# A change to a kernel

A Trainium2 kernel in Tile. Each change is traced through the code before it is run; then its result is given, and at the end why.

## The inputs

From the reference program:

~~~python
D_MODEL = 2048
BATCH = 1
SEQ = 256
DEPTH = 1
DEC_BATCH = 1
DEC_SEQ = 256
PAST_LEN = 128
MIX_WIDTH = D_MODEL
RWKV_WIDTH = MIX_WIDTH // 2
CONV_WIDTH = MIX_WIDTH - RWKV_WIDTH
HEAD_SIZE = 64
RWKV_HEADS = RWKV_WIDTH // HEAD_SIZE
CONV_TAPS = 3
DECAY_RANK = 64
AAA_RANK = 64
GATE_RANK = 160
RWKV_COLS = 3 * RWKV_WIDTH + 2 * DECAY_RANK + AAA_RANK + GATE_RANK
CONV_COLS = 3 * CONV_WIDTH
IN_COLS = RWKV_COLS + CONV_COLS
D_FF = -(-8 * D_MODEL // (3 * 256)) * 256
N_MOD = 6
RMS_EPS = 1e-6
LNX_EPS = 64e-5
kernel_name = "hymba_rwkv7_shortconv_adaln_encoder"
_first_inputs = setup_inputs
~~~

The reference program's inputs, by name, type and shape:

~~~text
x_prompt: float32 [1, 256, 2048]
x_sample: float32 [1, 256, 2048]
c_prompt: float32 [1, 2048]
c_sample: float32 [1, 2048]
w_ada: float32 [1, 2048, 12288]
b_ada: float32 [1, 12288]
norm1_g: float32 [1, 2048]
w_in: float32 [1, 2048, 6496]
mu_shift: float32 [1, 3424]
w0_decay: float32 [1, 2, 1024]
w2_decay: float32 [1, 2, 64, 1024]
a0: float32 [1, 1024]
a2: float32 [1, 64, 1024]
g2_gate: float32 [1, 160, 1024]
k_k: float32 [1, 1024]
k_a: float32 [1, 1024]
r_k: float32 [1, 16, 64]
lnx_g: float32 [1, 1024]
lnx_b: float32 [1, 1024]
conv_w: float32 [1, 3, 1024]
w_out: float32 [1, 2048, 2048]
norm2_g: float32 [1, 2048]
w_ffn_gate: float32 [1, 2048, 5632]
w_ffn_up: float32 [1, 2048, 5632]
w_ffn_down: float32 [1, 5632, 2048]
norm_f_g: float32 [2048]
~~~

## The kernel

This version passes the check below. Parts that the changes do not touch are left out, as marked.

~~~python
from collections import defaultdict
from contextlib import ExitStack
import heapq
import numpy as np
import concourse.bass as bass
import concourse.tile as tile
from concourse import mybir
from concourse._compat import with_exitstack
F32 = mybir.dt.float32
F32R = mybir.dt.float32r
AF = mybir.ActivationFunctionType
ALU = mybir.AluOpType
D = 2048
KT = D // 128
T = 512
TQ = 256
RW = 1024
NPAIR = 8
DFF = 5632
FT = DFF // 128
NCH = 4
FCH = FT // NCH
RMS_EPS = 1e-6
LNX_EPS = 64e-5
KAPPA = float(np.exp(-0.5))
G0 = 7
CLOCK_WINDOW, COLD, HOT = 3.413333, 0.4, 0.75
WINDOW, LEAST = 3.8, 0.45
LOOK, LOOK_PRIO = 0.15, 8
LAST_OUT, LAST_DOWN, FIRST_FFN = 4, 4, 4
ADA0 = ((0, 1), (1, 1)) + tuple((k, 2) for k in range(2, 14, 2)) + ((14, 1), (15, 1))
ADA_AT = ((0, 1, 2), (3, 4), (5,), (6,), (7,), (8,), (), ())
ADA_PE, ADA_LATE = (9, 10, 11), (12, 13, 14, 15)
P_MU, P_W0F, P_W0B, P_A0, P_KK, P_KA, P_RK, P_LG, P_LB = 0, 27, 35, 43, 51, 59, 67, 75, 83
P_CONV, P_N1, P_N2, P_NF, P_BADA, P_C = 91, 115, 131, 147, 163, 259
NP = 291
C_ID, C_STR, C_INC, C_I32, C_TWO, C_ONE, C_SEL, C_EVEN, C_ODD, C_UNIT, C_LO = (
    0, 128, 192, 256, 288, 352, 353, 355, 356, 357, 389)
NC = 391
class Slot:
    of = {}
    def __init__(self, name, pool, cols):
        self.name, self.pool, self.cols = name, pool, cols
        self.acc = []
        Slot.of[name] = self
        self.cur = self.base = None
        self.psum = name[0] == "b" and name[1:].isdigit()
class VT:
    def __init__(self, slot, dtype=F32, name=None):
        self.slot, self.dtype, self.name = slot, dtype, name or slot.name
        self.t = None
    def ap(self):
        if self.t is None:
            s = self.slot
            self.t = s.pool.tile([128, s.cols], self.dtype, tag=s.name, name=self.name, bufs=1)
        return self.t
    def v(self):
        return V(self, 0, 128, np.arange(self.slot.cols), ())
# ... lines 59 to 93 left out
    def __init__(self, vt, p0, p1, idx, ops):
        self.vt, self.p0, self.p1, self.idx, self.ops = vt, p0, p1, idx, ops
    def __getitem__(self, key):
        if not isinstance(key, tuple):
            key = (key,)
        a, b, _ = key[0].indices(self.p1 - self.p0)
        idx = self.idx[key[1:]] if len(key) > 1 else self.idx
        return V(self.vt, self.p0 + a, self.p0 + b, idx, self.ops + (("get", key),))
    def rearrange(self, pat, **kw):
        return V(self.vt, self.p0, self.p1, _rearr(self.idx, pat, kw), self.ops + (("rearrange", pat, kw),))
    def to_broadcast(self, shape):
        return V(self.vt, self.p0, self.p1, np.broadcast_to(self.idx, shape[1:]), self.ops + (("bc", shape),))
    def bitcast(self, dt):
        return V(self.vt, self.p0, self.p1, self.idx, self.ops + (("bit", dt),))
    def ap(self):
        t = self.vt.ap()
        for o in self.ops:
            if o[0] == "get":
                t = t[o[1]]
            elif o[0] == "rearrange":
                t = t.rearrange(o[1], **o[2])
            elif o[0] == "bc":
                t = t.to_broadcast(o[1])
            else:
                t = t.bitcast(o[1])
        return t
    def region(self):
        bits = np.zeros(self.vt.slot.cols, np.uint8)
        bits[self.idx.ravel()] = 1
        return self.vt, self.p0, self.p1, int.from_bytes(np.packbits(bits).tobytes(), "big")
class Scratch:
    def __init__(self, t):
        self.t, self.slot = t, Slot("dram", None, 1)
        self.slot.cur = self
    def view(self, fn, r0=0, r1=1):
        return ScratchView(self, fn, r0, r1)
class ScratchView:
    def __init__(self, s, fn, r0, r1):
        self.s, self.fn, self.r0, self.r1 = s, fn, r0, r1
    def ap(self):
        return self.fn(self.s.t)
    def region(self):
        return self.s, self.r0, self.r1, 1
def R(x):
    return x.ap() if isinstance(x, (V, ScratchView)) else x
class Program:
    SAME = {"pe": 0.0, "act": 0.145, "dve": 0.13, "pool": 0.12, "sp": 0.0}
    @classmethod
    def latency(cls, a, b):
        if a == b:
            return cls.SAME[a]
        return 0.18 if b == "pe" else 0.2 if a == "pe" else 0.13
    def __init__(self):
        self.nodes = []
        self.hold = None
    def add(self, eng, dur, fn, reads, writes, prio, table=None, nbytes=0, rows=1.0):
# ... lines 150 to 175 left out
    def schedule(self):
# ... lines 177 to 200 left out
        while done < n:
# ... lines 202 to 267 left out
            for j in succ[i]:
                ready_at[j] = max(ready_at[j], end + self.latency(e, nodes[j][0]))
                left[j] -= 1
                if left[j] == 0:
                    heapq.heappush(pend[nodes[j][0]], (ready_at[j], j))
        order.sort(key=lambda i: (start[i], i))
        self.makespan = max(start)
        self.start = start
        return order
TABLES = {AF.Exp: ("exp",), AF.Tanh: ("sig", "exp", "silu"), AF.Sigmoid: ("sig",), AF.Silu: ("silu",),
          AF.Sqrt: ("sqrt",)}
@with_exitstack
def hymba_layer_kernel(ctx: ExitStack, tc: tile.TileContext, xT, par, cst, w_ada0, w_ada1, w_in0, w_in1,
                       w_lora, w_out, w_gu0, w_gu1, w_down, yT):
    nc = tc.nc
    P = Program()
    add = P.add
    def pe(mms, prio, after=()):
        def price(m):
            cols, n = m[1].idx.size, m[3]
            if m[6]:
                return n / 2400.0 + 0.0133
            if cols > 64:
                return 0.124 if m[1].p1 - m[1].p0 <= 64 else max(0.218, n / 597.0)
            if cols > 32:
                return max(0.081, 0.0277 + n / 1200.0)
            return max(0.037, 0.0205 + n / 2400.0, min(0.056, 0.03 + n / 2400.0))
        cost = sum(price(m) for m in mms)
        rows = sum((1 if m[6] else 4) * m[3] / 2400.0 * (m[1].p1 - m[1].p0) * m[1].idx.size
                   for m in mms) / (16384 * cost)
        def fn():
            return [nc.tensor.matmul(R(out), lhsT=R(l), rhs=R(r), start=start, stop=stop)
                    for out, l, r, n, start, stop, one in mms]
        add("pe", cost, fn, [m[1] for m in mms] + [m[2] for m in mms] + list(after), [m[0] for m in mms], prio,
            table=mms[0][6],
            rows=rows)
    def mm(out, l, r, n, start=True, stop=True):
        return (out, l, r, n, start, stop, False)
    def tr(items, prio):
        def fn():
            return [nc.tensor.transpose(R(out), R(i), R(idn)) for out, i, idn in items]
        add("pe", (0.003 + items[0][0].idx.size / 1200.0) * len(items), fn,
            [i[1] for i in items] + [items[0][2]], [i[0] for i in items], prio)
    def held(out):
        return 0.1 * (out.p1 - out.p0 < 128)
    def act(out, in_, func, n, prio, scale=1.0, bias=0.0):
        ex = [x for x in (scale, bias) if isinstance(x, V)]
        add("act", (0.05 if in_.vt.slot.psum else 0.095) + n / 1200.0 + 0.09 * len(ex) + held(out),
            lambda: nc.scalar.activation(out=R(out), in_=R(in_), func=func, scale=R(scale), bias=R(bias)),
            [in_] + ex, [out], prio, table=TABLES.get(func))
    def acopy(out, in_, n, prio, scale=1.0):
        act(out, in_, AF.Copy, n, prio, scale=scale)
    def tt(out, a, b, op, n, prio, eng="dve"):
        e = nc.vector if eng == "dve" else nc.gpsimd
        add(eng, 0.07 + n / 960.0 + held(out) if eng == "dve" else 0.1 + n / 445.0,
            lambda: e.tensor_tensor(out=R(out), in0=R(a), in1=R(b), op=op), [a, b], [out], prio)
    def stt(out, a, s, b, op0, op1, n, prio, eng="dve"):
        e = nc.vector if eng == "dve" else nc.gpsimd
        add(eng, 0.07 + n / 960.0 + 0.06 * isinstance(s, V) if eng == "dve" else 0.1 + n / 720.0,
            lambda: e.scalar_tensor_tensor(out=R(out), in0=R(a), scalar=R(s), in1=R(b), op0=op0, op1=op1),
            [a, b, s], [out], prio)
    def ts(out, a, s1, op0, n, prio, s2=None, op1=None, fast=True, eng="dve"):
        e = nc.vector if eng == "dve" else nc.gpsimd
        def fn():
            if s2 is None:
                return e.tensor_scalar(out=R(out), in0=R(a), scalar1=R(s1), scalar2=None, op0=op0)
            return e.tensor_scalar(out=R(out), in0=R(a), scalar1=R(s1), scalar2=R(s2), op0=op0, op1=op1)
        cost = 0.07 + n / (1920.0 if fast else 960.0) if eng == "dve" else 0.1 + n * 0.0036
        cost += 0.06 * (isinstance(s1, V) + isinstance(s2, V)) + held(out)
        add(eng, cost, fn, [a, s1, s2], [out], prio)
    def recip(out, a, n, prio):
        add("dve", (0.08 if n < 64 else -0.06) + n / 120.0,
            lambda: nc.vector.reciprocal(out=R(out), in_=R(a)), [a], [out], prio)
    def scan(out, m, x, prio):
        add("dve", 1.13, lambda: nc.vector.tensor_tensor_scan(
            out=R(out), data0=R(m), data1=R(x), initial=0.0, op0=ALU.mult, op1=ALU.add), [m, x], [out], prio)
    def pset(out, val, n, prio):
        add("pool", 0.1 + n * 0.001, lambda: nc.gpsimd.memset(R(out), val), [], [out], prio)
    def dma(out, in_, nbytes, prio, eng="sp", after=()):
        e = nc.sync if eng == "sp" else nc.gpsimd
        cost = (0.65 if prio in (S_PRE, S_FIN) else 0.45) if eng == "sp" else 1.04
        add(eng, cost, lambda: e.dma_start(R(out), R(in_)), [in_, *after], [out], prio, nbytes=nbytes)
    def tr32(out, in_, n, prio):
        add("dve", 0.37 if n == 256 else 0.05 + n / 560.0, lambda: nc.vector.transpose(R(out), R(in_)), [in_], [out], prio)
    S_SPLIT, S_EVAC, S_CORE, S_FIN, S_PRE, S_MISC, S_ADA, S_MAIN = 0, 1, 2, 3, 4, 5, 8, 9
    S_HEAD, S_REV = 2, S_CORE
    cp = ctx.enter_context(tc.tile_pool(name="const", bufs=1))
    gp = ctx.enter_context(tc.tile_pool(name="arena", bufs=1))
    pp = ctx.enter_context(tc.tile_pool(name="banks", bufs=1, space=bass.MemoryType.PSUM))
    drp = ctx.enter_context(tc.tile_pool(name="dram", bufs=1, space=bass.MemoryType.DRAM))
    def const(name, cols, dt=F32):
        return VT(Slot(name, cp, cols), dt).v()
    cs = const("cs", NC)
    pm = const("pm", NP)
    md = const("md", 192).rearrange("p (a k q) -> p a k q", a=6, q=2)
    mue, muo, omu = const("mue", 27), const("muo", 27), const("omu", 27)
    oka = const("oka", 8)
# ... lines 365 to 370 left out
    asum = const("asum", 256)
    eLv, rs4 = const("eL", 16), const("rs4", 12)
    row_pre, row_fin, row_bon, row_mean = const("rowp", 64), const("rowf", 64), const("rowb", 128), const("rowm", 128)
    r1s = [Slot(f"r{i}", gp, 1024) for i in range(16)]
    gs = [Slot(f"g{i}", gp, 1040 if i == 14 else 1024) for i in range(24)]
    raws = [Slot(f"w{i}", gp, 1024) for i in range(3)]
    hls = [Slot(f"h{i}", gp, 1024) for i in range(4)]
    g = [VT(s).v() for s in gs]
    raw0 = [VT(s).v() for s in raws]
    hl = [VT(s, F32R).v() for s in hls]
    aw = VT(Slot("aw", gp, 1024)).v()
    aacc = VT(Slot("aacc", gp, 1024)).v()
    wide = {"aw": aw, "aacc": aacc}
    bank = [VT(Slot(f"b{i}", pp, 512)).v() for i in range(8)]
    low = hls[0:2] + raws + [Slot.of[n] for n in ("aw", "aacc")] + gs[20:24]
    for s in low + hls[2:4] + r1s + gs[0:20]:
        VT(s).ap()
    ident = cs[:, C_ID:C_ID + 128]
    mstr = cs[:, C_STR:C_STR + 64]
    minc = cs[:, C_INC:C_INC + 64]
    i32 = cs[:, C_I32:C_I32 + 32]
    two = [cs[:, C_TWO + 32 * j:C_TWO + 32 * j + 32] for j in range(2)]
    ones = cs[:, C_ONE:C_ONE + 1]
    unit = cs[:, C_UNIT:C_UNIT + 32]
    selq = cs[:, C_SEL:C_SEL + 2]
    def pcol(base, i):
        return pm[:, base + i:base + i + 1]
    def fwd(v):
        return v.rearrange("p (q t) -> p q t", q=2)
    def rev(v):
        return fwd(v)[:, :, ::-1]
    wcount = {"raw": 0, "hl": 0, "ada": 0}
    ada_ring = [g[i] for i in (13, 14, 15, 18, 19, 20)]
    def split(src, n, keep=None):
        h = hl[wcount["hl"] % len(hl)]
        if keep:
            h = keep.pop(0)
        else:
            wcount["hl"] += 1
        hi, lo = h[:, 0:n], h[:, 512:512 + n]
        acopy(hi, src, n, S_SPLIT)
        tt(lo, src, hi.bitcast(F32), ALU.subtract, n, S_SPLIT)
        return hi, lo
    def load(src, prio=S_EVAC, kind="raw", nbytes=1 << 19, cols=1024):
        ring = raw0 if kind == "raw" else ada_ring
        t = ring[wcount[kind] % len(ring)][:, 0:cols]
        wcount[kind] += 1
        dma(t, src, nbytes, prio)
        return t
    def products(hi, lo, ah, al, ps, first, last, done):
        n = ah.idx.size
        pe([(ps, hi, ah, n, first, False, True), (ps, hi, al, n, False, False, True),
            (ps, lo, ah, n, False, last, True)], S_MAIN)
        if done is not None:
            done()
    def stream(blocks, tiles, upto=None, at=None, prio=S_EVAC, keep=None):
        at = at if at is not None else {"i": 0}
        while at["i"] < (len(tiles) if upto is None else upto):
            i = at["i"]
            if i % 8 == 0:
                at["raw"] = load(blocks(i // 8), prio)
            if i % 4 == 0:
                c = 128 * (i % 8)
                at["hl"] = split(at["raw"][:, c:c + 512], 512, keep)
            w = slice(128 * (i % 4), 128 * (i % 4) + 128)
            products(at["hl"][0][:, w], at["hl"][1][:, w], *tiles[i])
            at["i"] += 1
    bctr = {"n": 0}
    def next_bank(n=2):
        bctr["n"] += 1
        return bank[bctr["n"] % n]
    def mtile(acts, ps, done, t0=0, t1=T):
        n = len(acts)
        return [(acts[k][:, t0:t1], acts[k][:, T + t0:T + t1], ps, k == 0, k == n - 1,
                 (lambda: done(ps)) if k == n - 1 else None) for k in range(n)]
    def rms(sqacc, ps, psb, out, rs, prio, w0=0, w1=4):
        n = w1 - w0
        pe([mm(ps[:, w:w + 1], sqacc[:, 128 * w:128 * w + 128], ones, 1) for w in range(w0, w1)], prio)
        var, r, t = (rs[:, 4 * i + w0:4 * i + w1] for i in range(3))
        ts(var, ps[:, w0:w1], RMS_EPS, ALU.add, n, prio, fast=False)
        act(r, var, AF.Sqrt, n, prio)
        recip(r, r, n, prio)
        newton(r, var, t, n, prio)
        pe([mm(psb[:, 128 * w:128 * w + 128], r[:, w - w0:w - w0 + 1].to_broadcast([128, 128]), ident, 128)
            for w in range(w0, w1)], prio)
        if out is not None:
            acopy(out, psb, T, prio)
    def newton(r, var, t, n, prio):
        tt(t, r, r, ALU.mult, n, prio)
        tt(t, t, var, ALU.mult, n, prio)
        ts(t, t, -0.5, ALU.mult, n, prio, 1.5, ALU.add)
        tt(r, r, t, ALU.mult, n, prio)
    def sumsq(x, tmp, acc, first, prio):
        n = x.idx.size
        if first:
            act(acc, x, AF.Square, n, prio)
        else:
            act(tmp, x, AF.Square, n, prio)
            tt(acc, acc, tmp, ALU.add, n, prio)
    dma(cs, cst, 512 * NC, S_SPLIT)
    dma(pm, par, 148992, S_SPLIT)
    pset(e_rms, RMS_EPS, 1, S_SPLIT)
    pset(e_lnx, LNX_EPS, 1, S_SPLIT)
    pset(cmask, 1.0, T, S_MISC)
    pset(cmask[:, ::64], 0.0, 8, S_MISC)
    cin = pm[:, P_C:P_C + 32].rearrange("p (k q) -> p k q", q=2)
    act(sil, cin, AF.Silu, 32, S_SPLIT)
    def spread_sil():
        pset(sil32, 0.0, 512, S_SPLIT)
        acopy(sil32[:, :, 0:2], sil, 32, S_SPLIT)
    spread_sil()
    mu = pm[:, P_MU:P_MU + 27]
    ts(mue, mu, cs[:, C_EVEN:C_EVEN + 1], ALU.mult, 27, S_MISC)
    ts(muo, mu, cs[:, C_ODD:C_ODD + 1], ALU.mult, 27, S_MISC)
    ts(omu, mu, -1.0, ALU.mult, 27, S_MISC, 1.0, ALU.add)
    ts(oka, pm[:, P_KA:P_KA + 8], -1.0, ALU.mult, 8, S_MISC, 1.0, ALU.add)
    ts(ba1[:, 0:16], pm[:, P_BADA + 16:P_BADA + 32], 1.0, ALU.add, 16, S_MISC)
    ts(ba1[:, 16:32], pm[:, P_BADA + 64:P_BADA + 80], 1.0, ALU.add, 16, S_MISC)
    hn = [VT(s, F32R).v() for s in r1s]
    xt = [g[k // 2][:, T * (k % 2):T * (k % 2) + T] for k in range(KT)]
    rst, sqa = g[8][:, 0:T], g[8][:, T:2 * T]
    accs = [bank[i] for i in (0, 1, 2, 3, 4, 5, 7)]
    def ada_mm(ps, ws, k0, prio):
        n = ws[0].idx.size
        pe([mm(ps[32 * i:32 * i + 32, 0:n], sil32[:, k0 + i, :], w, n, k0 == 0, k0 + 4 == KT)
            for i, w in enumerate(ws)], prio)
    def ada_sum(ps, ar, pt, n, prio):
        acopy(ar, ps[:, 0:n], n, prio)
        pe([mm(pt[32 * e:32 * e + 32, 2 * j:2 * j + 2], ar[:, 128 * j + 32 * e:128 * j + 32 * e + 32], selq, 2,
               j == 0, j == n // 128 - 1) for j in range(n // 128) for e in range(4)], prio)
    def ada_blocks(k0, nk):
        n = 256 * nk
        for kk in range(0, KT, 4):
            b = 4 * k0 + kk // 4 * nk
            t = [load(w_ada0[b + i], S_CORE, "ada") for i in range(nk)]
            ada_mm(bank[6], [t[i * nk // 4][:, n * (i % (4 // nk)):n * (i % (4 // nk)) + n] for i in range(4)],
                   kk, S_CORE)
    def ada_mod(k0, nk):
# ... lines 509 to 511 left out
        for a, c in enumerate((pm[:, P_BADA + k0:P_BADA + k0 + nk], ba1[:, k0:k0 + nk])):
            tt(md[:, a, k0:k0 + nk, :], m[:, a], c[:, :, None].to_broadcast([128, nk, 2]), ALU.add, 2 * nk, S_EVAC)
        o = md[:, 1, k0:k0 + nk, :]
        tt(o, o, pm[:, P_N1 + k0:P_N1 + k0 + nk][:, :, None].to_broadcast([128, nk, 2]), ALU.mult, 2 * nk, S_EVAC)
        for k in range(k0, k0 + nk):
            x, f = xt[k], g[10][:, 512 * (k % 2):512 * (k % 2) + 512]
            for q in range(2):
                s = slice(TQ * q, TQ * q + TQ)
                act(f[:, s], x[:, s], AF.Identity, TQ, S_EVAC, scale=md[:, 1, k, q:q + 1], bias=md[:, 0, k, q:q + 1])
            acopy(hn[k][:, 0:T], f, T, S_EVAC)
            tt(hn[k][:, T:], f, hn[k][:, 0:T].bitcast(F32), ALU.subtract, T, S_EVAC)
    def head_tiles(acts, accs, done):
        n = len(accs)
        return [(acts[k][:, 0:T], acts[k][:, T:2 * T], accs[m], k == 0, k == len(acts) - 1,
                 (lambda m=m: done(m)) if k == len(acts) - 1 else None) for k in range(len(acts)) for m in range(n)]
    def load_x():
        for j in range(8):
            dma(g[j].rearrange("p (k t) -> p k t", k=2),
                xT[256 * j:256 * j + 256, :].rearrange("(k p) t -> p k t", p=128), 1 << 19, S_SPLIT)
        for k in range(KT):
            sumsq(xt[k], g[9][:, 512 * (k % 2):512 * (k % 2) + 512], sqa, k == 0, S_CORE)
        rms(sqa, bank[5], bank[5], rst, rs4, S_CORE)
        for k in range(KT):
            tt(xt[k], xt[k], rst, ALU.mult, T, S_CORE)
    def shift(ps, i, out, prio):
        act(out, ps, AF.Copy, T, prio, scale=omu[:, i:i + 1])
        o, p = fwd(out), fwd(ps)
        stt(o[:, :, 1:], p[:, :, :TQ - 1], mue[:, i:i + 1], o[:, :, 1:], ALU.mult, ALU.add, T, prio)
        stt(o[:, :, :TQ - 1], p[:, :, 1:], muo[:, i:i + 1], o[:, :, :TQ - 1], ALU.mult, ALU.add, T, prio)
    v_t = g[16][:, 0:T]
    r_t, hk_t = g[17][:, 0:T], g[17][:, T:2 * T]
    rkv = [r_t, hk_t, v_t]
    def rkv_done(p, j):
        return lambda ps: shift(ps, 3 + 3 * p + j, rkv[j], S_EVAC)
    lv = [VT(gs[i], F32R).v() for i in (4, 5, 13)]
    lw = [lv[0][:, 0:T], lv[0][:, T:2 * T], lv[1][:, 0:T]]
    lg = [lv[1][:, T:2 * T], lv[2][:, 0:T], lv[2][:, T:2 * T]]
    lr = [g[21][:, 0:T], g[21][:, T:2 * T], g[23][:, 0:T]]
    lt = [g[i // 2][:, T * (i % 2):T * (i % 2) + T] for i in range(4)]
    def parts(out, x, rows, mask):
        o, x = out[0:rows], x[0:rows]
        acopy(o, x, T, S_EVAC)
        stt(o, o.bitcast(F32), cs[0:rows, C_LO + mask:C_LO + mask + 1], x, ALU.mult, ALU.add, T, S_EVAC)
    ycat = [Scratch(drp.tile([128, T], F32, name=f"yc{i}")) for i in range(16)]
    def all_of(s):
        return s.view(lambda t: t)
    cc, cz = g[22][:, 0:T], g[22][:, T:2 * T]
    def conv_c(ps):
        acopy(cc, ps, T, S_EVAC)
    def conv_x(ps):
        tt(cz, cc, ps, ALU.mult, T, S_EVAC)
    def conv_b(i):
        def f(ps):
            act(cc, cz, AF.Copy, T, S_EVAC, scale=pcol(P_CONV + 8, i))
            o, z = fwd(cc), fwd(cz)
            stt(o[:, :, 1:], z[:, :, :TQ - 1], pcol(P_CONV, i), o[:, :, 1:], ALU.mult, ALU.add, T, S_EVAC)
            stt(o[:, :, :TQ - 1], z[:, :, 1:], pcol(P_CONV + 16, i), o[:, :, :TQ - 1], ALU.mult, ALU.add, T, S_EVAC)
            tt(cc, cc, ps, ALU.mult, T, S_EVAC)
            dma(all_of(ycat[8 + i]), cc, 1 << 18, S_EVAC)
        return f
    def head_done(m):
        if m < 3:
            shift(accs[m], m, lr[m], S_EVAC)
            if m == 0:
                for h in range(2):
                    a, b = slice(64 * h, 64 * h + 64), slice(64 - 64 * h, 128 - 64 * h)
                    act(lt[h][a], lr[0][a], AF.Tanh, T, S_EVAC)
                    dma(lt[h][b], lt[h][a], 1 << 17, S_EVAC)
                    parts(lw[h], lt[h], 128, 0)
            elif m == 1:
                acopy(lt[2][0:64], lr[1][0:64], T, S_EVAC)
                dma(lt[2][64:128], lt[2][0:64], 1 << 17, S_EVAC)
# ... lines 584 to 588 left out
            else:
                act(lr[2], lr[2], AF.Sigmoid, T, S_EVAC)
                acopy(lg[0], lr[2], T, S_EVAC)
                tt(lg[1], lr[2], lg[0].bitcast(F32), ALU.subtract, T, S_EVAC)
        elif m < 6:
            rkv_done(0, m - 3)(accs[m])
        else:
            conv_c(accs[m])
    head, at = head_tiles(hn, accs, head_done), {"i": 0}
    for i, (k0, nk) in enumerate(ADA0):
# ... lines 599 to 601 left out
        else:
            stream(lambda i: w_in0[i], head, G0 * ADA0[i - 1][0], at, S_HEAD)
        ada_mod(k0, nk)
    stream(lambda i: w_in0[i], head, at=at, prio=S_HEAD)
    def ada_rest(gi, slots=None, prio=S_ADA):
        ps = bank[5 if slots is None else 6]
        if slots is not None:
            ws = [VT(s).v()[:, 0:1024] for s in slots]
            for b, w in enumerate(ws):
                dma(w, w_ada1[gi, b], 1 << 19, S_ADA)
            for b in range(0, KT // 2, 2):
                ada_mm(ps, [ws[b + i // 2][:, 512 * (i % 2):512 * (i % 2) + 512] for i in range(4)], 2 * b, prio)
            ada_sum(ps, tmp(), ps, T, S_MISC)
        else:
            for kk in range(KT):
                w = wide["aw"][:, 512 * (kk % 2):512 * (kk % 2) + 512]
                dma(w, w_ada1[gi, kk // 2, :, 512 * (kk % 2):512 * (kk % 2) + 512], 1 << 18, S_ADA,
                    after=[hn[KT - 1]] if gi == 0 and kk < 2 else [])
                for q in range(2):
                    c = wide["aacc"][:, T * q:T * q + T]
                    if kk == 0:
                        ts(c, w, sil[:, kk, q:q + 1], ALU.mult, T, S_ADA)
                    else:
                        stt(c, w, sil[:, kk, q:q + 1], c, ALU.mult, ALU.add, T, S_ADA)
            a = wide["aacc"].rearrange("p (q j e i) -> p e q j i", q=2, j=4, e=4)
            pe([mm(ps[32 * e:32 * e + 32, 128 * q:128 * q + 128], unit, a[:, e, q], 128)
                for q in range(2) for e in range(4)], S_MISC)
            tr32(asum, ps[:, 0:256], 256, S_MISC)
        kind, k0 = 2 + gi // 4, 4 * (gi % 4)
        m = ps[:, 0:8].rearrange("p (j q) -> p j q", q=2)
        if slots is None:
            m = asum.rearrange("p (q j i) -> p j q i", q=2, j=4)[:, :, :, 0]
        o = md[:, kind, k0:k0 + 4, :]
        c = ba1[:, 16 + k0:20 + k0] if kind == 4 else pm[:, P_BADA + 16 * kind + k0:P_BADA + 16 * kind + k0 + 4]
        tt(o, m, c[:, :, None].to_broadcast([128, 4, 2]), ALU.add, 8, S_MISC)
        if kind == 4:
            tt(o, o, pm[:, P_N2 + k0:P_N2 + k0 + 4][:, :, None].to_broadcast([128, 4, 2]), ALU.mult, 8, S_MISC)
    H = [slice(0, 64), slice(64, 128)]
    SLOT_B, SLOT_K = (0, 1), (1, 0)
    LQ = [[g[2 * h + d][:, 0:512].rearrange("p (c x) -> p c x", c=8) for d in range(2)] for h in range(2)]
    LR = [[g[2 * h + d][:, 512:1024].rearrange("p (c x) -> p c x", c=8) for d in range(2)] for h in range(2)]
    FE = [g[6 + d].rearrange("p (a c x) -> p a c x", a=2, c=8) for d in range(2)]
    KEY = [g[8 + d].rearrange("p (c h x) -> p c h x", c=8, h=2) for d in range(2)]
    XZ = g[12][:, 0:1024].rearrange("p (u x) -> p u x", u=16)
    X, Z = XZ[:, :, 0:32], XZ[:, :, 32:64]
    BK = [g[8 + d].rearrange("p (c s t) -> p c s t", c=8, s=2) for d in range(2)]
    SV = [g[10 + h].rearrange("p (d c x) -> p d c x", d=2, c=8) for h in range(2)]
    E = [g[14][:, 520 * d:520 * d + 520].rearrange("p (c t) -> p c t", c=8) for d in range(2)]
    UI = g[12][:, 0:1024].rearrange("p (s t) -> p s t", s=32)
    W = g[14][:, 0:512].rearrange("p (s t) -> p s t", s=32)
    AD = g[14][:, 512:1024].rearrange("p (u t) -> p u t", u=16)
    PZ = g[14][:, 512:1024].rearrange("p (u x) -> p u x", u=16)
    TM = g[15][:, 0:256]
    RHS = g[15][:, 0:256].rearrange("p (d q x) -> p d q x", d=2, q=2)
    S0 = g[15][:, 256:512].rearrange("p (d q x) -> p d q x", d=2, q=2)
    AO = g[15][:, 512:1024].rearrange("p (u t) -> p u t", u=16)
# ... lines 658 to 664 left out
    def cbank():
        cb["n"] += 1
        return bank[2 + cb["n"] % 3]
    def head_sums(ps, x, n, prio):
        m = 128 // n
        pe([mm(ps[32 * w:32 * w + 32, 0:n], two[j], x[:, 128 * w + n * j:128 * w + n * j + n], n, j == 0, j == m - 1)
            for j in range(m) for w in range(4)], prio)
    hrow = {n: Scratch(drp.tile([2, T], F32, name=f"hr{n}")) for n in ("pre", "bon", "mean", "var")}
    vrow, vrev = (Scratch(drp.tile([T, 128], F32, name=n)) for n in ("vrow", "vrev"))
    def spread(name, row, out, prio):
        for h in range(2):
            dma(hrow[name].view(lambda t, h=h: t[h:h + 1, :].rearrange("h (j t) -> (h j) t", t=row.idx.size), h, h + 1),
                row[h::row.idx.size // 4, :], 2048, prio)
        for h in range(2):
            dma(out[64 * h:64 * h + 64], hrow[name].view(lambda t, h=h: t[h:h + 1, :].to_broadcast([64, T]), h, h + 1),
                1 << 17, prio)
    def low_rank(p):
        A, pb = S_PRE, bank[6]
# ... lines 683 to 698 left out
        A, pb = S_PRE, bank[6]
        act(kk_t, hk_t, AF.Square, T, A, scale=pcol(P_KK, p))
# ... lines 701 to 710 left out
        act(a_t, a_t, AF.Identity, T, A, scale=pcol(P_KA, p), bias=oka[:, p:p + 1])
# ... lines 712 to 717 left out
    def core(p):
        A = S_CORE
# ... lines 720 to 726 left out
        def values(d, h, a, b, c):
            def src(t):
                t = t.rearrange("(c r) f -> r c f", r=64)[:, :, 64 * h:64 * h + 64]
                return t[:, c - b + a + 1:c + 1][:, ::-1] if d else t[:, c:c + b - a]
            dma(SV[h][H[1 - h], d, a:b, :], (vrow, vrev)[d].view(src), (b - a) << 14, S_REV)
# ... lines 732 to 802 left out
        F, S = [slice(64 * h, 64 * h + 32) for h in range(2)], [slice(64 * h + 32, 64 * h + 64) for h in range(2)]
# ... lines 804 to 809 left out
        acopy(Z[F[0]], p2[F[0]], T, A, scale=-1.0)
        acopy(Z[F[1]], p2[F[1]], T, A, scale=-1.0)
        yb, first = bank[7], []
        DQ = [(d, q) for d in range(2) for q in range(2)]
        for n in range(4):
            def sv(h, d, q):
                return SV[h][:, d, (4 * q + n - 1) % 8 if h == 0 else 4 * q + n, :]
            def y_out(h, d, q):
                t0 = 256 * q + 64 * (3 - n if d else n)
                return yb[H[h], t0:t0 + 64]
# ... lines 820 to 862 left out
        A, pb = S_FIN, bank[7]
# ... lines 864 to 878 left out
    def w_in_tiles(done):
        b0 = wb["n"]
        wb["n"] += 2
        stream(lambda i: w_in1[b0 + i], mtile(hn, next_bank(), done))
# ... lines 883 to 885 left out
    x1 = [x1v[m // 2][:, T * (m % 2):T * (m % 2) + T] for m in range(KT)]
    def load_y(i, dst, prio):
        y = dst[:, T:].bitcast(F32)
        if i != NPAIR - 1:
            dma(y, all_of(ycat[i]), 1 << 18, prio)
        else:
            y = y0
        acopy(dst[:, 0:T], y, T, prio)
        tt(dst[:, T:], y, dst[:, 0:T].bitcast(F32), ALU.subtract, T, prio)
    def gated_add(kind, m):
        def f(ps):
            for q in range(2):
                s = slice(TQ * q, TQ * q + TQ)
                stt(x1[m][:, s], ps[:, s], md[:, kind, m, q:q + 1], x1[m][:, s], ALU.mult, ALU.add, TQ, S_EVAC)
        return f
    def gated_half(kind, m, q):
        def f(ps):
            s = slice(TQ * q, TQ * q + TQ)
            stt(x1[m][:, s], ps, md[:, kind, m, q:q + 1], x1[m][:, s], ALU.mult, ALU.add, TQ, S_EVAC)
            sumsq(x1[m][:, s], tmp()[:, s], sqa2[:, s], False, S_EVAC)
        return f
    def halves(blocks, acts, done, tiles, last, slots, norm, at):
        kept = [VT(x, F32R).v() for x in slots]
        for q in range(2):
            part = []
            for m in range(KT - last, KT):
                part += mtile(acts, next_bank(5)[:, 0:TQ], done(m, q), TQ * q, TQ * q + TQ)
            if q == 0:
                stream(blocks, tiles, at=at)
                stream(blocks, tiles + part, at=at, keep=list(kept))
            else:
                for i, t in enumerate(part):
                    w = 128 * (i % 4)
                    products(kept[i // 4][:, w:w + 128], kept[i // 4][:, 512 + w:640 + w], *t)
            norm(q, slice(TQ * q, TQ * q + TQ))
# ... lines 921 to 947 left out
    tq = {"n": 0}
    def tmp():
        tq["n"] += 1
        return tmpq[tq["n"] % len(tmpq)]
    accs2 = [bank[i] for i in (0, 1, 2, 3, 4, 6)]
    rst2, sqa2 = bank[7], g[23][:, T:2 * T]
    for i in range(8):
        load_y(i, yr[i], S_EVAC)
    def out_done(m):
        def f(ps):
            gated_add(2, m)(ps)
            save_x1(m)
            sumsq(x1[m], tmp(), sqa2, m == 0, S_EVAC)
        return f
    def out_half(m, q):
        def f(ps):
            gated_half(2, m, q)(ps)
            if q:
                save_x1(m)
        return f
    tiles = head_tiles(yr, accs2, lambda m: out_done(m)(accs2[m]))
    for m in range(len(accs2), KT - LAST_OUT):
        tiles += mtile(yr, next_bank(5), out_done(m))
    hn2 = [VT(s, F32R).v() for s in r1s[0:8] + gs[0:8]]
    rstq = [bank[7], bank[5]]
    def hn2_half(k, q):
        t, s = tmp(), slice(TQ * q, TQ * q + TQ)
        stt(t[:, s], x1[k][:, s], md[:, 4, k, q:q + 1], rstq[q][:, s], ALU.mult, ALU.mult, TQ, S_EVAC)
        act(hn2[k][:, s], t[:, s], AF.Identity, TQ, S_EVAC, bias=md[:, 3, k, q:q + 1])
        stt(hn2[k][:, T + TQ * q:T + TQ * q + TQ], t[:, s], md[:, 3, k, q:q + 1], hn2[k][:, s].bitcast(F32),
            ALU.add, ALU.subtract, TQ, S_EVAC)
        act(x1[k][:, s], t[:, s], AF.Identity, TQ, S_EVAC, bias=md[:, 3, k, q:q + 1])
    def norm2(q, s):
        rms(sqa2, rstq[q], rstq[q], None, rs4, S_SPLIT, 2 * q, 2 * q + 2)
        for k in range(FIRST_FFN):
            hn2_half(k, q)
    x1d = [Scratch(drp.tile([128, T], F32, name=f"x1d{m}")) for m in range(KT)]
    def save_x1(m):
        dma(all_of(x1d[m]), x1[m], 1 << 18, S_EVAC)
    at = {"i": 0}
    stream(lambda i: w_out[1, i], tiles, 8 * len(accs2), at)
    spread_sil()
    for gi, slots in zip(ADA_PE, (gs[8:16], r1s[0:8], gs[8:16])):
        ada_rest(gi, slots)
    halves(lambda i: w_out[1, i], yr, out_half, tiles, LAST_OUT, gs[8:16], norm2, at)
    for k in range(FIRST_FFN, KT):
        for q in range(2):
            hn2_half(k, q)
    ua = [VT(s, F32R).v()[:, 0:2 * T] for s in gs[18:20] + r1s[8:14]]
    ub = [VT(s, F32R).v()[:, 0:2 * T] for s in gs[8:16]]
    def rows_of(j):
        return 4 * (j // 2) + j % 2, 4 * (j // 2) + j % 2 + 2
    def make_u(j):
        x, y = (x1[k] for k in rows_of(j))
        b11, b12, b21, b22 = x[:, 0:TQ], x[:, TQ:T], y[:, 0:TQ], y[:, TQ:T]
        tt(b11, b12, b11, ALU.subtract, TQ, S_MISC)
        tt(b12, b22, b12, ALU.add, TQ, S_MISC)
        tt(b22, b22, b11, ALU.add, TQ, S_MISC)
        tt(b21, b21, b22, ALU.subtract, TQ, S_MISC)
        for u, v in ((ua[j], x), (ub[j], y)):
            acopy(u[:, 0:T], v, T, S_MISC)
            tt(u[:, T:], v, u[:, 0:T].bitcast(F32), ALU.subtract, T, S_MISC)
    actd = [Scratch(drp.tile([128, T], F32, name=f"act{f}")) for f in range(FT)]
    sg = {}
    def gate_done(f_):
        def f(ps):
            sg[f_] = tmp()
            act(sg[f_], ps, AF.Silu, T, S_EVAC)
        return f
    def up_done(f_):
        def f(ps):
            t = sg.pop(f_)
            tt(t, t, ps, ALU.mult, T, S_EVAC)
            dma(all_of(actd[f_]), t, 1 << 18, S_EVAC)
        return f
    def head2_done(m):
        (gate_done if m < 3 else up_done)(m % 3)(accs2[m])
    tiles, at = head_tiles(hn2, accs2, head2_done), {"i": 0}
    n0 = FIRST_FFN * len(accs2)
    kept = [VT(x, F32R).v() for x in gs[16:20] + [Slot.of[n] for n in ("aw", "aacc")]]
    for q in range(2):
        s = slice(TQ * q, TQ * q + TQ)
        part = [(ah[:, s], al[:, s], ps[:, s], first and q == 0, last, done)
                for ah, al, ps, first, last, done in tiles[:n0]]
        if q == 0:
            stream(lambda i: w_gu0[i], part, at=at, keep=list(kept))
        else:
            for i, t in enumerate(part):
                w = 128 * (i % 4)
                products(kept[i // 4][:, w:w + 128], kept[i // 4][:, 512 + w:640 + w], *t)
    for j in range(KT // 2):
        make_u(j)
    stream(lambda i: w_gu0[i], tiles, at=at)
    for j in range(2):
        stream(lambda i, j=j: w_gu1[2 * j + i], mtile(hn2, bank[j], (gate_done, up_done)[j](3)))
    def ring(slots, dt=F32R):
        v, n = [VT(s, dt).v() for s in slots], [0]
        def take():
            n[0] += 1
            return v[(n[0] - 1) % len(v)]
        return take
    ring_raw = ring(raws + [Slot.of["aw"]], F32)
    ring_s = ring([Slot.of["aacc"], gs[23]], F32)
    ring_parts = [ring(x) for x in (hls[0:2], hls[2:4], gs[16:18], r1s[14:16])]
    gate2, up2, sums2 = (VT(gs[i]).v() for i in (20, 21, 22))
    def pair_weights(f, j, n):
        x, y = ring_raw(), ring_s()
        ha, la, hs, ls = (r() for r in ring_parts)
        for a in range(2):
            b = 2 * (2 * (f + 1 - a - 3) + j) + n // 2
            dma(x[:, 512 * a:512 * a + 512], w_gu1[b][:, 512 * (n % 2):512 * (n % 2) + 512], 1 << 18, S_EVAC)
        acopy(ha[:, 0:768], x[:, 256:1024], 768, S_SPLIT)
        two256 = [128, 2, 256]
        tt(y[:, 0:512].rearrange("p (a c) -> p a c", a=2), x[:, 0:256][:, None, :].to_broadcast(two256),
           x[:, 256:768].rearrange("p (a c) -> p a c", a=2), ALU.subtract, 512, S_SPLIT)
        tt(y[:, 512:768], x[:, 512:768], y[:, 0:256], ALU.subtract, 256, S_SPLIT)
        tt(y[:, 768:1024], x[:, 768:1024], y[:, 512:768], ALU.subtract, 256, S_SPLIT)
        acopy(hs, y, 1024, S_SPLIT)
        tt(la[:, 0:768], x[:, 256:1024], ha[:, 0:768].bitcast(F32), ALU.subtract, 768, S_SPLIT)
        tt(ls, y, hs.bitcast(F32), ALU.subtract, 1024, S_SPLIT)
        def part(h, l, c):
            return h[:, c:c + 128], l[:, c:c + 128]
        return [([part(ha, la, c + 128 * i) for c in (256, 512, 0)],
                 [part(hs, ls, c + 128 * i) for c in (0, 512, 256, 768)]) for i in range(2)]
    def half(t, i):
        return t[:, TQ * i:TQ * i + TQ], t[:, T + TQ * i:T + TQ * i + TQ]
    def pair_products(f, j, banks):
        place = [[(0, 0, 0), (0, 1, 1), (1, 1, 0)], [(3, 0, 1), (2, 0, 0), (2, 1, 1), (1, 0, 1)]]
        seen = {}
        for n in range(KT // 4):
            ws = pair_weights(f, j, n)
            for g_ in range(2):
                for i in range(2):
                    k = 2 * n + i
                    x, y = (hn2[r] for r in rows_of(k))
                    xs = [[half(x, 0), half(y, 0), half(ub[k], 0)],
                          [half(ua[k], 0), half(ub[k], 1), half(ua[k], 1), half(y, 1)]][g_]
                    for (hi, lo), (ah, al), (b, c, end) in zip(ws[i][g_], xs, place[g_]):
                        ps, stop = banks[b][:, TQ * c:TQ * c + TQ], bool(end) and k == KT // 2 - 1
                        pe([(ps, hi, ah, TQ, k == 0 and b not in seen, False, True),
                            (ps, hi, al, TQ, False, False, True), (ps, lo, ah, TQ, False, stop, True)], S_MAIN,
                           after=[seen[b]] if k == 0 and b in seen else [])
                        seen.setdefault(b, ps)
    def pair_sums(banks, out):
        s_ = sums2
        t1, t2, p1 = s_[:, 0:TQ], s_[:, TQ:T], s_[:, T:T + TQ]
        p2, p5, p6, p7 = (banks[b][:, TQ * c:TQ * c + TQ] for b, c in ((0, 1), (3, 0), (2, 0), (2, 1)))
        acopy(p1, banks[0][:, 0:TQ], TQ, S_EVAC)
        tt(t1, p1, p6, ALU.add, TQ, S_EVAC)
        tt(out[:, 0:TQ], p1, p2, ALU.add, TQ, S_EVAC)
        tt(t2, t1, p7, ALU.add, TQ, S_EVAC)
        tt(out[:, 3 * TQ:], t2, p5, ALU.add, TQ, S_EVAC)
        tt(t1, t1, p5, ALU.add, TQ, S_EVAC)
        tt(out[:, TQ:3 * TQ], s_[:, 0:T], banks[1], ALU.add, T, S_EVAC)
    for f in range(4, FT, 2):
        pair_products(f, 0, bank[4:8])
        pair_sums(bank[4:8], gate2)
        act(gate2, gate2, AF.Silu, 2 * T, S_EVAC)
        pair_products(f, 1, bank[0:4])
        pair_sums(bank[0:4], up2)
        tt(up2, up2, gate2, ALU.mult, 2 * T, S_EVAC)
        for i in range(2):
            dma(all_of(actd[f + i]), up2[:, T * i:T * i + T], 1 << 18, S_EVAC)
    by_pair = [s for j in range(KT // 2)
               for s in [v.vt.slot for v in (hn2[rows_of(j)[0]], hn2[rows_of(j)[1]], ua[j], ub[j])]]
    place = [by_pair[0:FCH], by_pair[FCH:2 * FCH]]
    sums = [VT(s).v() for s in by_pair[2 * FCH:2 * FCH + 8]]
    x1 = [sums[m // 2][:, T * (m % 2):T * (m % 2) + T] for m in range(KT)]
    def halves_of(slots):
        return [t[:, T * i:T * i + T] for t in (VT(s).v() for s in slots) for i in range(2)]
    early = halves_of([Slot.of[n] for n in ("aw", "aacc")])
    in_act, in_x1 = halves_of(r1s[14:16] + gs[16:17]), halves_of(gs[17:18] + by_pair[2 * FCH + 8:])
    hl[:] = [VT(s, F32R).v() for s in hls]
    raw0[:] = [VT(s).v() for s in raws]
    tmpv = [VT(gs[i]).v() for i in (20, 21, 22)]
    tmpq[:] = [tmpv[i // 2][:, T * (i % 2):T * (i % 2) + T] for i in range(6)]
    sqa2 = VT(gs[23]).v()[:, T:]
    bctr["n"] = 3
    def load_act(c, i, after=()):
        a = VT(place[c % 2][i], F32R).v()[:, 0:2 * T]
        t = early.pop(0) if early else in_act[(FCH * c + i) % len(in_act)]
        dma(t, all_of(actd[FCH * c + i]), 1 << 18, S_EVAC, after=after)
        acopy(a[:, 0:T], t, T, S_EVAC)
        tt(a[:, T:], t, a[:, 0:T].bitcast(F32), ALU.subtract, T, S_EVAC)
        return a
    def load_x1(m, after=()):
        if m < KT:
            dma(in_x1[m % len(in_x1)], all_of(x1d[m]), 1 << 18, S_EVAC, after=after)
    def add_x1(m, q0, q1):
        xt = in_x1[m % len(in_x1)]
        for q in range(q0, q1):
            s = slice(TQ * q, TQ * q + TQ)
            stt(x1[m][:, s], x1[m][:, s], md[:, 5, m, q:q + 1], xt[:, s], ALU.mult, ALU.add, TQ, S_EVAC)
    AHEAD = 3
    def down_done(c, m):
        def f(ps):
            if c == 0:
                acopy(x1[m], ps, T, S_EVAC)
            else:
                tt(x1[m], x1[m], ps, ALU.add, T, S_EVAC)
            if c == NCH - 1:
                add_x1(m, 0, 2)
                sumsq(x1[m], tmp(), sqa2, m == 0, S_EVAC)
                load_x1(m + AHEAD, [x1[m]])
            elif m < FCH:
                coming.append(load_act(c + 1, m, [x1[m]]))
            elif c == NCH - 2 and m >= KT - AHEAD:
                load_x1(m - (KT - AHEAD), [x1[m]])
        return f
    def down_half(m, q):
        def f(ps):
            s = slice(TQ * q, TQ * q + TQ)
            tt(x1[m][:, s], x1[m][:, s], ps, ALU.add, TQ, S_EVAC)
            add_x1(m, q, q + 1)
            sumsq(x1[m][:, s], tmp()[:, s], sqa2[:, s], False, S_EVAC)
            if q == 0:
                load_x1(m + AHEAD, [x1[m][:, s]])
        return f
    acts = [load_act(0, i) for i in range(FCH)]
    wide.update((n, VT(Slot.of[n]).v()) for n in ("aw", "aacc"))
    for c in range(NCH):
        tiles, last, coming = [], LAST_DOWN * (c + 1 == NCH), []
        for m in range(KT - last):
            tiles += mtile(acts, next_bank(5), down_done(c, m))
        if not last:
            stream(lambda i, c=c: w_down[c, i], tiles)
            acts = coming
        if c == 0:
            for gi in ADA_LATE:
                ada_rest(gi)
    def norm_f(q, s):
        b = bank[7 - q]
        rms(sqa2, b, b, None, rs4, S_SPLIT, 2 * q, 2 * q + 2)
        for m in range(0, KT, 2):
            o = fwd(tmp())
            for j in range(2):
                stt(o[:, j], x1[m + j][:, s], pcol(P_NF, m + j), b[:, s], ALU.mult, ALU.mult, TQ, S_EVAC)
            dma(yT[128 * m:128 * m + 256, s].rearrange("(k p) t -> p k t", p=128), o, 1 << 18, S_EVAC)
    halves(lambda i: w_down[NCH - 1, i], acts, down_half, tiles, LAST_DOWN, place[0], norm_f, {"i": 0})
    order = P.schedule()
    with tc.manual_schedule():
        for i in order:
            P.nodes[i][2]()
def _cols(v):
    return np.ascontiguousarray(np.asarray(v).reshape(-1, 128).T)
def _blocks(tiles):
    n = tiles.shape[0]
    return np.ascontiguousarray(tiles.reshape(n // 8, 8, 128, 128).transpose(0, 2, 1, 3)).reshape(n // 8, 128, 1024)
def _mtiles(w):
    k, m = w.shape
    return w.reshape(k // 128, 128, m // 128, 128).transpose(2, 0, 1, 3).reshape(-1, 128, 128)
def _ktiles(w):
    k, m = w.shape
    return w.reshape(k // 128, 128, m // 128, 128).transpose(0, 2, 1, 3).reshape(-1, 128, 128)
def _consts():
    c = np.zeros((128, NC), np.float32)
    p, s = np.arange(128), np.arange(128) % 64
    t = np.arange(64)
    c[:, C_ID:C_ID + 128] = np.eye(128)
    c[:, C_I32:C_I32 + 32] = p[:, None] % 32 == np.arange(32)[None, :]
    c[:, C_STR:C_STR + 64] = s[:, None] < t[None, :]
    c[:, C_INC:C_INC + 64] = s[:, None] <= t[None, :]
    c[:, C_TWO:C_TWO + 32] = p[:, None] // 64 == np.arange(32)[None, :]
    c[:, C_TWO + 32:C_TWO + 64] = p[:, None] // 64 + 16 == np.arange(32)[None, :]
    c[:, C_ONE] = 1.0 / D
    c[0::32, C_SEL] = c[1::32, C_SEL + 1] = 1.0
    c[:, C_EVEN] = p % 2 == 0
    c[:, C_ODD] = p % 2 == 1
    c[:, C_UNIT:C_UNIT + 32] = 1.0
    c[64:, C_LO] = c[32:64, C_LO + 1] = -1.0
    return c
def _layout(inp):
    a = {k: np.asarray(v) for k, v in inp.items()}
    out = {}
    out["xT"] = np.ascontiguousarray(np.concatenate([a["x_prompt"][0], a["x_sample"][0]], 0).T)
    wf0 = 3 * RW
    wa0, wg0 = wf0 + 128, wf0 + 192
    low = [np.arange(wf0, wf0 + 128), np.r_[wa0:wa0 + 64, wg0 + 128:wg0 + 160], np.arange(wg0, wg0 + 128)]
    rkv = [[np.arange(j * RW + 128 * p, j * RW + 128 * p + 128) for j in range(3)] for p in range(NPAIR)]
    mu = a["mu_shift"][0]
    mcols = low + [c for p in rkv for c in p]
    par = np.zeros((128, NP), np.float32)
    for i, c in enumerate(mcols):
        par[:len(c), P_MU + i] = mu[c]
    par[:, P_W0F:P_W0F + 8] = _cols(a["w0_decay"][0, 0])
    par[:, P_W0B:P_W0B + 8] = _cols(a["w0_decay"][0, 1])
# ... lines 1234 to 1238 left out
    par[:, P_N2:P_N2 + 16] = _cols(a["norm2_g"][0])
    par[:, P_NF:P_NF + 16] = _cols(a["norm_f_g"])
    par[:, P_BADA:P_BADA + 96] = _cols(a["b_ada"][0])
    par[:, P_C:P_C + 32:2] = _cols(a["c_prompt"][0])
# ... lines 1243 to 1245 left out
    wa = a["w_ada"][0]
    w0, blocks = wa[:, :2 * D].reshape(KT // 4, 4, 128, 2, KT, 128), []
    for k0, nk in ADA0:
        w = w0[:, :, :, :, k0:k0 + nk].transpose(0, 1, 2, 4, 3, 5).reshape(KT // 4, nk, 4 // nk, 128, 256 * nk)
        blocks.append(w.transpose(0, 1, 3, 2, 4).reshape(-1, 128, 1024))
    out["w_ada0"] = np.concatenate(blocks)
    w1 = wa[:, 2 * D:].reshape(KT // 2, 2, 128, 16, 512).transpose(3, 0, 2, 1, 4)
    out["w_ada1"] = np.ascontiguousarray(w1).reshape(16, KT // 2, 128, 1024)
    wi = a["w_in"][0]
    head = np.zeros((D, G0 * 128), np.float32)
    cv0 = 3 * RW + 352
    conv = [[np.arange(cv0 + j * RW + 128 * p, cv0 + j * RW + 128 * p + 128) for j in (1, 2, 0)] for p in range(NPAIR)]
    for i, c in enumerate(low + rkv[0] + conv[0][:1]):
        head[:, 128 * i:128 * i + len(c)] = wi[:, c]
    out["w_in0"] = _blocks(_ktiles(head))
    order = conv[0][1:]
# ... lines 1262 to 1265 left out
    for p in range(NPAIR):
        s = slice(128 * p, 128 * p + 128)
        for i, w in enumerate((a["w2_decay"][0, 0], a["w2_decay"][0, 1], a["a2"][0])):
            wl[p, :, 128 * i:128 * i + 128] = np.concatenate([w[:, s]] * 2)
# ... lines 1270 to 1280 left out
    dn = a["w_ffn_down"][0]
    out["w_down"] = np.stack([_blocks(_mtiles(dn[FCH * 128 * c:FCH * 128 * (c + 1)])) for c in range(NCH)])
    return out
_INS = ["xT", "par", "cst", "w_ada0", "w_ada1", "w_in0", "w_in1", "w_lora", "w_out", "w_gu0", "w_gu1", "w_down"]
def kernel(**inputs):
    import concourse.bacc as _bacc
    from concourse.bass_utils import run_bass_kernel_spmd as _run
    lay = _layout(inputs)
    nc = _bacc.Bacc("TRN2", target_bir_lowering=False, num_devices=1)
    arrays, args = {}, []
    for name in _INS:
        arrays[f"in_{name}_dram"] = lay[name]
        args.append(nc.dram_tensor(f"in_{name}_dram", lay[name].shape, F32, kind="ExternalInput").ap())
    yT = nc.dram_tensor("out_yT_dram", (D, T), F32, kind="ExternalOutput").ap()
# ... lines 1295 to 1300 left out
~~~

## The check

Each version is built for the chip and then run in the instruction-level simulator with its race detector on. The run must end, and the outputs must be finite and agree with the reference within bounds. A version can fail by a data race, a semaphore race, a deadlock, NaN or inf, wrong values, a read of memory that it has not written, or a refusal by the build. The simulator fills memory that was never written with NaN and refuses most reads of bytes that still belong to an earlier tile. Tile gives a tile its slot at its first write; tiles of one tag take their slots in the order in which the code first writes them, while other ready work may be reordered; a deadlock over slots is found when the kernel is built. The race detector takes semaphore waits and drains, with what follows from them, as order. Queue order serves between TensorE's matmuls and transposes, except in the row-tile case below; on another engine it does not order a compute instruction's write after an earlier compute instruction's read, whatever the distance. It also counts as data races, when nothing orders them, two engines on one PSUM bank and 32-partition quadrant, reads included; two matmuls from different row tiles of one tiling mode into one bank and quadrant; and two Pool instructions in which different Q7 cores both read or both write the same 16 partitions, the cores being counted from each operand's start partition. A wait on an engine's compute instruction covers its earlier compute instructions. Most reads of SBUF or PSUM bytes last written under another tensor's name are refused, padding included.

## Change 1, to the kernel above

~~~diff
--- before.py
+++ after.py
@@ -443,9 +443,13 @@
         n = len(acts)
         return [(acts[k][:, t0:t1], acts[k][:, T + t0:T + t1], ps, k == 0, k == n - 1,
                  (lambda: done(ps)) if k == n - 1 else None) for k in range(n)]
-    def rms(sqacc, ps, psb, out, rs, prio, w0=0, w1=4):
+    def rms(sqacc, ps, psb, out, rs, prio, w0=0, w1=4, more=None):
         n = w1 - w0
-        pe([mm(ps[:, w:w + 1], sqacc[:, 128 * w:128 * w + 128], ones, 1) for w in range(w0, w1)], prio)
+        for x in (sqacc, more):
+            if x is not None:
+                pe([mm(ps[:, w:w + 1], x[:, 128 * w:128 * w + 128], ones, 1,
+                       more is None or x is sqacc and w == w0, more is None or x is more and w + 1 == w1)
+                    for w in range(w0, w1)], prio)
         var, r, t = (rs[:, 4 * i + w0:4 * i + w1] for i in range(3))
         ts(var, ps[:, w0:w1], RMS_EPS, ALU.add, n, prio, fast=False)
         act(r, var, AF.Sqrt, n, prio)
@@ -1133,35 +1137,36 @@
     def load_x1(m, after=()):
         if m < KT:
             dma(in_x1[m % len(in_x1)], all_of(x1d[m]), 1 << 18, S_EVAC, after=after)
-    def add_x1(m, q0, q1):
-        xt = in_x1[m % len(in_x1)]
-        for q in range(q0, q1):
-            s = slice(TQ * q, TQ * q + TQ)
-            stt(x1[m][:, s], x1[m][:, s], md[:, 5, m, q:q + 1], xt[:, s], ALU.mult, ALU.add, TQ, S_EVAC)
     AHEAD = 3
     def down_done(c, m):
         def f(ps):
+            if c == NCH - 1:
+                gated_add(5, m)(ps)
+                sumsq(x1[m], tmp(), sqa2, m == 0, S_EVAC)
+                return
             if c == 0:
                 acopy(x1[m], ps, T, S_EVAC)
             else:
                 tt(x1[m], x1[m], ps, ALU.add, T, S_EVAC)
-            if c == NCH - 1:
-                add_x1(m, 0, 2)
-                sumsq(x1[m], tmp(), sqa2, m == 0, S_EVAC)
+            if m < FCH:
+                coming.append(load_act(c + 1, m, [x1[m]]))
+            if c == NCH - 2:
+                for q in range(2):
+                    s = slice(TQ * q, TQ * q + TQ)
+                    stt(x1[m][:, s], x1[m][:, s], md[:, 5, m, q:q + 1], in_x1[m % len(in_x1)][:, s], ALU.mult, ALU.add,
+                        TQ, S_MISC)
                 load_x1(m + AHEAD, [x1[m]])
-            elif m < FCH:
-                coming.append(load_act(c + 1, m, [x1[m]]))
-            elif c == NCH - 2 and m >= KT - AHEAD:
+            elif c == NCH - 3 and m >= KT - AHEAD:
                 load_x1(m - (KT - AHEAD), [x1[m]])
         return f
+    last_sq = VT(gs[19]).v()[:, 0:T]
     def down_half(m, q):
+        if m + 1 < KT:
+            return gated_half(5, m, q)
         def f(ps):
             s = slice(TQ * q, TQ * q + TQ)
-            tt(x1[m][:, s], x1[m][:, s], ps, ALU.add, TQ, S_EVAC)
-            add_x1(m, q, q + 1)
-            sumsq(x1[m][:, s], tmp()[:, s], sqa2[:, s], False, S_EVAC)
-            if q == 0:
-                load_x1(m + AHEAD, [x1[m][:, s]])
+            stt(x1[m][:, s], ps, md[:, 5, m, q:q + 1], x1[m][:, s], ALU.mult, ALU.add, TQ, S_EVAC)
+            act(last_sq[:, s], x1[m][:, s], AF.Square, TQ, S_EVAC)
         return f
     acts = [load_act(0, i) for i in range(FCH)]
     wide.update((n, VT(Slot.of[n]).v()) for n in ("aw", "aacc"))
@@ -1175,13 +1180,16 @@
         if c == 0:
             for gi in ADA_LATE:
                 ada_rest(gi)
+    rs_sb = VT(gs[18]).v()[:, 0:T]
     def norm_f(q, s):
         b = bank[7 - q]
-        rms(sqa2, b, b, None, rs4, S_SPLIT, 2 * q, 2 * q + 2)
+        rms(sqa2, b, b, None, rs4, S_SPLIT, 2 * q, 2 * q + 2, last_sq)
+        acopy(rs_sb[:, s], b[:, s], TQ, S_EVAC)
         for m in range(0, KT, 2):
-            o = fwd(tmp())
+            o, pool = fwd(tmp()), m in (2, 6, 10)
             for j in range(2):
-                stt(o[:, j], x1[m + j][:, s], pcol(P_NF, m + j), b[:, s], ALU.mult, ALU.mult, TQ, S_EVAC)
+                stt(o[:, j], x1[m + j][:, s], pcol(P_NF, m + j), rs_sb[:, s] if pool else b[:, s], ALU.mult, ALU.mult, TQ,
+                    S_EVAC, "pool" if pool else "dve")
             dma(yT[128 * m:128 * m + 256, s].rearrange("(k p) t -> p k t", p=128), o, 1 << 18, S_EVAC)
     halves(lambda i: w_down[NCH - 1, i], acts, down_half, tiles, LAST_DOWN, place[0], norm_f, {"i": 0})
     order = P.schedule()
~~~

### Trace

1. The hunks in order.
- `rms` gains `more`: a second row of one-column matmuls over another accumulator, with new start/stop flags, in `ps`.
- `add_x1` goes. `down_done` now multiplies by `md[:, 5]` and adds `in_x1` at c = 2, then uses `gated_add(5, m)` at c = 3. The loads of `x1d` move one chunk earlier.
- `last_sq` is a new VT on `gs[19]`. `down_half` uses `gated_half(5, m, q)` for m < 15, and for m = 15 squares into `last_sq`.
- `rs_sb` is a new VT on `gs[18]`, a copy of the PSUM row in `norm_f`. Three of the eight output pairs per q move to Pool.

2. Arithmetic of the residual. Chunks 0 to 2 build x1 = p0 + p1 + p2. At c = 2 the `stt` gives x1·gate + x, and at c = 3 `gated_add` gives p3·gate + x1. The sum is gate·(p0+p1+p2+p3) + x, as before. `gated_add` and `gated_half` close over the enclosing `x1`, which has been rebound to the views in `sums` before these functions run, so they hit the new buffers. The gate `md[:, 5]` comes from `ada_rest(gi)` for gi = 12..15, kind 2 + 12//4 = 5, traced after c = 0. Closed.

3. Loads of the residual. `in_x1` is halves of `gs[17:18] + by_pair[30:32]`, six halves. At c = 1, m = 13, 14, 15 load rows 0, 1, 2. At c = 2, m = 0 reads half 0 and loads row 3 into half 3; m = 6 reads half 0, loaded with row 6 at m = 3, after m = 0 read it. At m = 12 row 15 is loaded, and m = 13 asks for 16, which `if m < KT` drops. Each row is there before its read.

4. The accumulation in `rms`. With `more` set and q = 0, w = 0, 1: the first matmul has start, the one at w = 1 over `sqa2` has not, then `last_sq` w = 0 and 1 have no start, and the last has stop. The Trainium skill (PSUM) states that a start clears the bits of the whole bank over the written quadrants, and that a matmul without it overwrites where the bit is clear and adds where it is set. Column 1 is therefore overwritten by its first matmul and both columns then add. Right sums. For the earlier calls `more` is None and every flag is True, as before.

5. Pool operands. `stt(..., "pool")` takes `x1` (SBUF), `pcol` (SBUF), `rs_sb` (SBUF), and writes `tmp()` (SBUF). The copy from the bank is done by ACT through `acopy`. No Pool operand is in PSUM, so the bar on GpSimd reaching PSUM is not touched.

6. Who else owns `gs[18]` and `gs[19]`? `ua` is built from `gs[18:20] + r1s[8:14]`, so `ua[0]` is g18 and `ua[1]` is g19. `hn2` is r0..r7, then g0..g7; `ub` is g8..g15. `rows_of(0)` = (0, 2), `rows_of(1)` = (1, 3), `rows_of(2)` = (4, 6). So `by_pair` begins r0, r2, g18, g8, r1, r3, g19, g9, r4, r6, r8. FCH = 44 // 4 = 11, so `place[0]` is exactly these eleven slots, with g18 at index 2 and g19 at index 6. `place[1]` holds g10, r5, r7, r9, g11, g0, g2, r10, g12, g1, g3.

7. Is `place[0]` dead by the end? The activations of c = 3 lie in `place[1]`, so those of c = 2 in `place[0]` are finished with. But the last call is `halves(..., LAST_DOWN, place[0], norm_f, ...)`, where `kept = [VT(x, F32R).v() for x in slots]`. So `kept[2]` is on g18 and `kept[6]` on g19.

8. How many kept slots are used? `part` has 4 m × 11 acts = 44 tiles. The main list has 12 × 11 = 132 tiles, a multiple of four, so the `keep.pop(0)` splits come at 132, 136, ..., 172: eleven splits, all of `kept`. `kept[2]` holds the weights of part tiles 8..11 and `kept[6]` those of 24..27. With q = 1, `products(kept[i // 4]...)` reads all eleven again: i = 8..11 reads g18, i = 24..27 reads g19. Nothing rewrites them between.

9. Where do the new writes fall? In q = 0 the done of m = 15 fires at part tile 43 and traces `act(last_sq[:, 0:256], ...)`, a first write of a new tile under tag g19. Then `norm(0, ...)` traces `rms`, which reads `last_sq`, and `acopy(rs_sb[:, 0:256], ...)`, a first write under tag g18. Only then does the loop reach q = 1, whose products read `kept[2]` and `kept[6]`. The new tiles thus claim slots whose old tiles still have readers to come.

10. What does that give in the slots? `VT.ap` asks `s.pool.tile(..., tag=s.name, bufs=1)`: one slot per tag. The new tile gets its slot at its first write, after the old tile's release, and that release follows all of the old tile's accessors, the q = 1 matmuls included. So the ACT square into `last_sq` needs the q = 1 matmuls of tiles 24..27 to be over. Those are traced after it, and the rms matmuls of q = 0, which need `last_sq`, are traced before them with priority `S_SPLIT` against `S_MAIN`. The matmuls on PE run in program order, so an rms matmul ahead of tiles 24..27 waits for the square, and the square waits for matmuls behind it. The copy into `rs_sb` likewise needs the q = 1 matmuls that read `kept[2]` to be over.

11. Could a reorder avoid it? Running all the q = 1 reads of these two slots before the first square would. The kernel emits in the order of `P.schedule()` under `tc.manual_schedule()`; the conflict tests in `add` and `schedule` are left out. `Slot` carries `cur`, `base` and `acc` per slot, not per VT, which suggests the traced order of two VTs on one slot is kept, but the unseen lines could also refuse the return to an older VT. If the write were let through, the weights in g19 would be squares, giving wrong values or a refused read.

12. Weighing. The residual algebra, the loads, the PSUM flags and the Pool operands hold. The fault is the pair `gs[18]`, `gs[19]` picked as free although `halves` holds kept weights in both across `norm_f(0)`. Nothing printed gives them another home. The first effect expected is a cycle over single-buffer slots, found at build, with refusal by an unseen line, a refused read or wrong values as lesser chances. Forecast: deadlock.

Verdict before the run: it deadlocks (chance of passing: 4 in 100).

### Result

The version was refused by the build.

~~~text
ValueError: I-22556: Engine Pool is invalid for TensorScalarPtr instruction. Must be DVE. A scalar_tensor_tensor runs only on the Vector engine (DVE), and the compiler refuses the program. Use nc.vector.scalar_tensor_tensor
  line 1304, in kernel: hymba_layer_kernel(tc, *args, yT)
  line 1198, in hymba_layer_kernel: P.nodes[i][2]()
  line 327, in <lambda>: lambda: e.scalar_tensor_tensor(out=R(out), in0=R(a), scalar=R(s), in1=R(b), op0=op0, op1=op1),
~~~

## Trying a fix

The build refuses a scalar_tensor_tensor on Pool. Line 327 is the lambda in `stt`, 1198 the emission `P.nodes[i][2]()`, and 1304 the kernel's call. The only printed `stt` given "pool" is the new one in `norm_f`, for m in (2, 6, 10). Step 5 checked only where its operands lie. A repair must keep a multiplication on Pool in an accepted form: ACT scales by `pcol(P_NF, m + j)`, then Pool multiplies by `rs_sb` with `tensor_tensor`. This also avoids a Pool pointer scalar. The refusal came before slot allocation could finish, so the cycle of steps 6 to 10 remains: `halves` keeps weights in g18 and g19 across `norm_f(0)`. `aacc` and `aw` have no printed use after `ADA_LATE`, so `last_sq` and `rs_sb` move there.

~~~diff
--- before.py
+++ after.py
@@ -1160,5 +1160,5 @@
                 load_x1(m - (KT - AHEAD), [x1[m]])
         return f
-    last_sq = VT(gs[19]).v()[:, 0:T]
+    last_sq = VT(Slot.of["aacc"]).v()[:, 0:T]
     def down_half(m, q):
         if m + 1 < KT:
@@ -1181,5 +1181,5 @@
             for gi in ADA_LATE:
                 ada_rest(gi)
-    rs_sb = VT(gs[18]).v()[:, 0:T]
+    rs_sb = VT(Slot.of["aw"]).v()[:, 0:T]
     def norm_f(q, s):
         b = bank[7 - q]
@@ -1189,6 +1189,9 @@
             o, pool = fwd(tmp()), m in (2, 6, 10)
             for j in range(2):
-                stt(o[:, j], x1[m + j][:, s], pcol(P_NF, m + j), rs_sb[:, s] if pool else b[:, s], ALU.mult, ALU.mult, TQ,
-                    S_EVAC, "pool" if pool else "dve")
+                if pool:
+                    act(o[:, j], x1[m + j][:, s], AF.Copy, TQ, S_EVAC, scale=pcol(P_NF, m + j))
+                    tt(o[:, j], o[:, j], rs_sb[:, s], ALU.mult, TQ, S_EVAC, "pool")
+                else:
+                    stt(o[:, j], x1[m + j][:, s], pcol(P_NF, m + j), b[:, s], ALU.mult, ALU.mult, TQ, S_EVAC)
             dma(yT[128 * m:128 * m + 256, s].rearrange("(k p) t -> p k t", p=128), o, 1 << 18, S_EVAC)
     halves(lambda i: w_down[NCH - 1, i], acts, down_half, tiles, LAST_DOWN, place[0], norm_f, {"i": 0})
~~~

No printed Pool `stt` remains, and the ACT copy with a column scale is the form `shift` uses. The product is unchanged, and all Pool operands lie in SBUF from partition 0. The new tiles follow the last traced use of `aw` and `aacc`, at c = 0, so no later reader closes a cycle and no space is added. The remaining risk is in left-out scheduling lines and in ACT and DVE sharing the bank in `norm_f`, which Tile should serialise. A pass is likely. Chance of passing: 86 in 100.

The patched version passed the check.

The pass confirms that ACT's copy and Pool's `tensor_tensor` are accepted, with right values; the patched version was not run on a chip. It cures the refusal and gives up the fused form: twelve ACT copies are added. Keeping a multiplication on Pool was a choice, not a must: leaving these pairs to the default "dve" would also have removed the refusal. That the slot cycle "remains" is unproven: it rests on left-out scheduling lines, and no run tested the moves to `aacc` and `aw` alone. The Pool branch in `stt` still stands and could go.

## Why change 1 failed

The rule is stated by the message: a `scalar_tensor_tensor` runs on the Vector engine alone. `stt` already had its GpSimd branch in the passing kernel, but no printed call chose it: `norm_f` left `eng` at its default, "dve". A plain two-input multiply is a different instruction, which the build accepts on Pool.

On a chip. The build refuses this version, so no program exists and nothing reaches a chip.

The trace in hindsight. Step 5 fell short: what it says of the operands is true, but it left out the instruction. It closed with "No Pool operand is in PSUM, so the bar on GpSimd reaching PSUM is not touched". It checked where the operands lie and assumed that Pool has the instruction. The printed `stt` helper shows `e.scalar_tensor_tensor` on `nc.gpsimd`, and nothing vouched for that branch.

The recount of steps 6 to 8 holds: eleven slots, 132 + 44 tiles, g18 and g19 at indices 2 and 6. Step 10's slot cycle was not run. Each Pool `stt` reads `rs_sb`, which depends on `last_sq`, so emission had likely passed first writes of both without a complaint; that does not settle the later reads, which rest on lines left out. Step 12 named the cycle as the fault and forecast a deadlock; the fault that the build reported is another. The patched version lacks the overlap, so its pass does not show whether the cycle was real.

To carry over. When a change sends a helper's operation to another engine, check that the builder accepts that very instruction there, besides where its operands lie. A helper's engine argument that no printed call uses is no evidence that the branch builds.
